# A change to a kernel

A Trainium2 kernel in raw Bass. Each change is traced through the code before it is run; then its result is given, and at the end why.

## The inputs

From the reference program:

~~~python
D_MODEL = 1024
BATCH = 1
SEQ = 256
DEPTH = 1
D_MIX = D_MODEL
N_MIXERS = 4
GROUP_W = D_MIX // N_MIXERS
CONF_KERNEL = 31
CONF_GROUPS = 4
GN_EPS = 1e-5
SCONV_KERNEL = 3
ATT_HEADS = 4
HEAD_DIM = GROUP_W // ATT_HEADS
MOBA_BLOCK = 256
MOBA_TOP_K = 3
Q_BLOCK = 128
LRU_BLOCKS = 4
LRU_BLOCK_W = GROUP_W // LRU_BLOCKS
LRU_CONV = 4
LRU_C = 8.0
D_FF = 4 * D_MODEL
RMS_EPS = 1e-6
CONF_COLS = 2 * GROUP_W
SC_COLS = 3 * GROUP_W
ATT_COLS = 3 * GROUP_W
LRU_COLS = 2 * GROUP_W
IN_COLS = CONF_COLS + SC_COLS + ATT_COLS + LRU_COLS
DEPTH_2 = 2
N_META = 16
N_A_LAYERS = DEPTH_2 // 2
N_B_LAYERS = DEPTH_2 - N_A_LAYERS
POOL_WINDOWS = (2, 4, 8, 16)
POOL_GROUP = D_MODEL // len(POOL_WINDOWS)
SB_HEADS = 16
SB_HEAD_DIM = D_MODEL // SB_HEADS
PEER_HEADS = 8
PEER_N_KEYS = 128
PEER_N_EXPERTS = PEER_N_KEYS * PEER_N_KEYS
PEER_TOPK = 16
PEER_QUERY_DIM = 256
PEER_HALF = PEER_QUERY_DIM // 2
PEER_CHUNK = 16
EPS = 1e-6
_drawn_inputs = setup_inputs
def setup_inputs(seed=0):
    out = dict(first_inputs(seed))
    for name, value in second_inputs(seed + 1).items():
        if name != "x":
            out[name + "_2"] = value
    return out
def setup_inputs(seed=0):
    import zlib
    import numpy as np
    out = dict(_drawn_inputs(seed))
    spreads = {}
    factors = {'conf_dw_b': 2.699,
     'conf_gn_b': 4.446,
     'lru_ba': 8.0,
     'lru_bx': 8.0,
     'norm_mix_2': 6.02,
     'norm_ffn_2': 3.685,
     'kv_norm_2': 6.039,
     'k_norm_2': 8.0,
     'q_norm_2': 8.0}
    for name, (base, spread) in spreads.items():
        noise = np.random.default_rng([zlib.crc32(name.encode()), seed]).standard_normal(out[name].shape)
        drawn = base * np.exp(spread * noise) if base else spread * noise
        out[name] = __import__('jax').numpy.asarray(drawn.astype(out[name].dtype))
    for name, factor in factors.items():
        out[name] = (out[name] * factor).astype(out[name].dtype)
    return out
~~~

## The kernel

This version passes the check below. Parts that the changes do not touch are left out, as marked.

~~~python
import math
from contextlib import ExitStack
import concourse.bass as bass
from concourse import mybir
F32, BF16 = mybir.dt.float32, mybir.dt.bfloat16
I32, U32 = mybir.dt.int32, mybir.dt.uint32
ALU = mybir.AluOpType
ACT = mybir.ActivationFunctionType
X = mybir.AxisListType.X
P = 128
BANK = 512
D = 1024
KD = D // P
T = 256
NT = T // P
META = 16
L = META + T
GW = 256
NC = GW // P
DFF = 4096
CHUNK = 512
FT = CHUNK // P
CONF_K, SC_K, LRU_K = 31, 3, 4
ATT_H, HD = 4, 64
LRU_C = 8.0
EPS, GN_EPS = 1e-6, 1e-5
PH, KEYS, TOPK = 8, 128, 16
EXPERTS = KEYS * KEYS
RING = 8
RING_W = 6
DEEP = 4
NEG = -1.0e30
MASKED = -3.0e38
POOL_GROUPS = 4
V_CONF = 0
V_SC = V_CONF + CONF_K * NC
V_LRUW = V_SC + SC_K * NC
V_DWB = V_LRUW + LRU_K * NC
V_GNG, V_GNB, V_LRUB, V_BA, V_BX, V_LAM = (V_DWB + NC * i for i in range(1, 7))
V_CHAN = V_LAM + NC
G_PREMIX, G_PREMLP, G_MIX0, G_KV, G_MIX1 = (V_CHAN + KD * i for i in range(5))
V_GAIN = 5 * KD
V_K = V_CHAN + V_GAIN
V_Q = V_K + 1
VECS = V_Q + 1
def program(nc, x, pre_mix_g, w_in, conf_dw_w, conf_dw_b, conf_gn_g, conf_gn_b, sconv_w, lru_conv_w,
# ... lines 47 to 50 left out
    with ctx:
        def sb(name, shape, dt=F32):
            return ctx.enter_context(nc.sbuf_tensor(name, shape, dt))
        named, count = {}, {}
        def S(name):
            if name not in named:
                named[name] = nc.alloc_semaphore(name=name)
                count[name] = 0
            return named[name]
# ... lines 60 to 69 left out
        W = 16912
        big = sb("big", [P, W + 16384])
        h = sb("residual", [P, 3, D])
        hn = sb("normed", [P, NT, D])
        ua = sb("ua", [P, 18 * 256])
        sc = sb("sc", [P, 17 * 256])
        gb = sb("gain_rows", [P, 2, D])
        vec = sb("vectors", [P, VECS])
# ... lines 78 to 110 left out
        ps = ctx.enter_context(nc.psum_tensor("ps", [P, 8 * BANK], F32))
        def bank(b, n=1):
            return ps[:, BANK * b:BANK * (b + n)]
        def cut(ap, lo, a, b):
            return ap[:, lo:lo + a * b].rearrange("p (a b) -> p a b", a=a)
        win = [cut(big, 4096 * c, KD, CHUNK) for c in range(5)]
        wout = cut(big, 5 * 4096, KD, D)
        tail = 28672
        alibi = cut(big, tail, ATT_H, 384)
        soft = cut(big, tail + 1536, ATT_H, 384)
        bd = big[:, tail + 3072:tail + 3584].rearrange("p (w c n) -> p w c n", w=2, c=NC)
        alibi_i = big[:, tail + 3584:tail + 3968].bitcast(I32)
        probs_t = cut(big, 0, ATT_H, 384)
        r_s, i_s, a_s, th_s, b_s = (cut(big, 1536 + 512 * i, NC, T) for i in range(5))
        sg, ub, uc, uq, uk, uv, gg, xc, gd = (cut(ua, 512 * i, NC, T) for i in range(9))
        zpad = cut(sc, 0, NC, CONF_K - 1 + T)
        spad = cut(sc, 572, NC, SC_K - 1 + T)
        xpad = cut(sc, 1088, NC, LRU_K - 1 + T)
        conv = cut(sc, 1606, NC, T)
        ht = cut(sc, 2118, KD, T)
        yt = hn[:, :, :].rearrange("p t (a n) -> p (t a) n", n=T)
        tmp = sc[:, 0:2048].rearrange("p (t n) -> p t n", t=NT)
        lam = [lam_s[:, NC * i:NC * (i + 1)] for i in range(6)]
        vrows = gb[:, 1, 0:P]
        grows = gb[:, 1, P:2 * P]
        w1b = [cut(big, 4096, KD, CHUNK), cut(big, 8192, KD, CHUNK)]
        w2b = [cut(big, 12288, FT, D), cut(big, 0, FT, D)]
        h2t = cut(ua, 0, KD, T)
        relu = cut(sc, 0, 2, T)
        act2 = cut(sc, 512, 4, T)
        KV0 = META + P
        keys_t0 = gb[:, :, :].rearrange("p a (j n) -> p (a j) n", n=KEYS)
        hnt = cut(big, 6144, KD, L)
        pooled = cut(big, 13312, KD, L)
        poolw = cut(big, 4096, 2 * POOL_GROUPS, GW)
        scale_row, ffn0_row = big[:, 12288:13312], big[:, 0:1024]
        ffn0_rows = big[:, 9344:10368]
        q_rows = [ua[:, 1024 + 256 * i:1280 + 256 * i] for i in range(2)]
        q_cols = [ua[:, 1536 + 256 * i:1792 + 256 * i] for i in range(2)]
        band, before = cut(ua, 2048, POOL_GROUPS, P), cut(ua, 2560, POOL_GROUPS, META)
        meta_before, meta_band = (cut(ua[0:META], 2624 + 64 * i, POOL_GROUPS, META) for i in range(2))
        hnm = ua[0:META, 2752:2752 + D]
        meta_t, meta_pooled = (cut(ua, 3776 + P * i, KD, META) for i in range(2))
        spread = ua[0:META, 4032:4032 + P]
        meta_poolw = hn[:, :, :].rearrange("p t (a n) -> p (t a) n", n=GW)
        meta_keys = hn[:, :, :].rearrange("p t (j n) -> p (t j) n", n=KEYS)
        meta_scale, meta_gain = gb[0:META, 0, :], sc[0:META, 1536:1536 + D]
        meta_rows = sc[0:META, 2560:2560 + D]
        meta_bank, meta_banks = bank(6), bank(6, 2)
        UP_BANKS = 2
        meta_q = sc[:, 3584:3584 + BANK]
        HEAD = P + META
        q_meta = cut(big, W + 2048, 2, PH * HEAD)
        meta_x, meta_sum = big[:, W + 4608:W + 4608 + D], big[:, W + 5632:W + 5632 + D]
        meta_ring = [big[:, W + 8192 + D * i:W + 8192 + D * (i + 1)] for i in range(RING)]
        scores = cut(sc, 0, 2 * PH + 1, 256)
        wq_peer = cut(big, W, KD, 2 * D)
        unseen, seen = big[:, 16512:16512 + L], big[:, 16784:16784 + P]
        ring_w = [big[:, W + D * i:W + D * (i + 1)] for i in range(RING_W)]
        kv_in = [cut(big, W + 6144, KD, META + P), cut(big, W + 6144, KD, P)]
        att_y = cut(big, W + 6144, KD, P)
        raw, sq, rows_n = (big[:, W + 7296 + D * i:W + 7296 + D * (i + 1)] for i in range(3))
        raw_m, kn_m = (big[0:HD, W + 10368 + BANK * i:W + 10368 + BANK * (i + 1)] for i in range(2))
        rows_m = big[0:META, W + 10368:W + 11392]
        Z = (META + P, L)
        tanh = [cut(big, W + 10368, 4, z) for z in Z]
        keep = [cut(big, W + 11456, 4, z + 1) for z in Z]
        wt = cut(big, W + 12548, 2, 4 * P)
        q_in = cut(big, W + 12548, KD, P)
# ... lines 180 to 182 left out
        v_meta = gb[0:META, 1, :]
        keys_t1 = cut(sc, 0, 2 * PH, KEYS)
        ring_at = [8320, 10368, 12416, 14464, 2048, 4096, 0]
        early_slot, late_slot = hn[:, :, :].rearrange("p t d -> p (t d)"), big[:, W + 14336:W + 16384]
        X_TILES = [(P, t, META + P * t) for t in range(NT)]
        META_TILE = (META, NT, 0)
        def normed(t):
            return (ffn0_rows, hn[:, 1, :])[t]
        def tile_banks(t):
            return bank(2 * t, 2)
        def act_squares(act, rows, t, tag, scratch):
            step(act, nc.scalar.activation(scratch[0:rows], h[0:rows, t, :], ACT.Square,
                                           accum_out=stats[0:rows, t:t + 1]), "act_order")
            act_root_mean(act, rows, t, tag)
# ... lines 197 to 202 left out
        def ffn0_transposes(pe, t):
            pe.wait_ge(S("ffn0_normed"), t + 1)
            for k in range(KD):
                last = nc.tensor.transpose(bank(4 * t + k // 4)[:, P * (k % 4):P * (k % 4 + 1)],
                                           normed(t)[:, P * k:P * (k + 1)], ident[:])
            last.then_inc(S("ffn0_t"), 1)
        def ffn0_transposes_out(dve, t):
            at = first_column(t)
            dve.wait_ge(S("ffn0_t"), t + 1)
            for j in range(2):
                nc.vector.tensor_copy(hnt[:, 4 * j:4 * j + 4, at:at + P], cut(bank(4 * t + j), 0, 4, P))\
                    .then_inc(S("ffn0_t_out"), 1)
        QUADS = 4
        TOK = P // QUADS
        def tile_units(layer, t):
            return [(layer, t, g, half) for g in range(QUADS) for half in range(2)]
        UNITS = tile_units(0, 0) + tile_units(0, 1) + tile_units(1, 0) + tile_units(1, 1)
        L0_UNITS = 16
        META_UNIT = len(UNITS)
        SPLIT, SLOTS = TOPK * L0_UNITS, TOPK * len(UNITS)
        SLOT_MOVES = 7 * TOPK
        def first_column(t):
            return META + P * t
        def opens_group(u):
            return u == 0 or UNITS[u][:3] != UNITS[u - 1][:3]
        def closes_group(u):
            return u + 1 == len(UNITS) or opens_group(u + 1)
        def group_of(u):
            return sum(opens_group(i) for i in range(u + 1)) - 1
# ... lines 232 to 239 left out
        def loaded(n):
            return S(f"pair{n % RING}_loaded{n // SPLIT}")
        def loads_of(n):
            return 16 * (n % SPLIT // RING + 1)
        rows_x = bank(2, 2)
        def ffn0_norm(dve, t):
            dve_inverse_rms(dve, t, P, t, "ffn0")
            step(dve, nc.vector.scalar_tensor_tensor(normed(t), h[:, t, :], stats[:, 9 + t:10 + t], ffn0_row,
                                                     ALU.mult, ALU.mult), "ffn0_normed")
        def queries_pe(pe, u):
            _, t, g, half = UNITS[u]
            at = first_column(t) + TOK * g
            if u >= 2:
                pe.wait_ge(S("q_rows_out"), u - 1)
            for k in range(KD):
                for j in range(QUADS):
                    cols = D * half + 256 * j
                    last = nc.tensor.matmul(bank(4 + u % 2)[TOK * j:TOK * (j + 1), 0:256], hnt[:, k, at:at + TOK],
                                            wq_peer[:, k, cols:cols + 256], start=(k == 0), stop=(k == KD - 1))
            last.then_inc(S("q_rows_done"), 1)
        def queries_act(act, u):
            act.wait_ge(S("q_rows_done"), u + 1)
            if u >= 2:
                act.wait_ge(S("q_t"), u - 1)
            nc.scalar.activation(q_rows[u % 2], bank(4 + u % 2)[:, 0:256], ACT.Copy).then_inc(S("q_rows_out"), 1)
        def query_columns_pe(pe, u):
            pe.wait_ge(S("q_rows_out"), u + 1)
            if u >= 1:
                pe.wait_ge(S("q_out"), u)
            for p in range(2):
                last = nc.tensor.transpose(bank(6)[:, P * p:P * (p + 1)], q_rows[u % 2][:, P * p:P * (p + 1)], ident[:])
            last.then_inc(S("q_t"), 1)
        def query_columns_act(act, u):
            act.wait_ge(S("q_t"), u + 1)
            if u >= 2:
                act.wait_ge(S("ffn0_scores_done"), u - 1)
            nc.scalar.activation(q_cols[u % 2], bank(6)[:, 0:256], ACT.Copy).then_inc(S("q_out"), 1)
        def scores0_pe(pe, u):
            half = UNITS[u][3]
            pe.wait_ge(S("q_out"), u + 1)
            if u >= 1:
                pe.wait_ge(S("ffn0_scores_out"), u)
            for j in range(QUADS):
                for p in range(2):
                    last = nc.tensor.matmul(bank(7)[TOK * j:TOK * (j + 1), P * p:P * (p + 1)],
                                            q_cols[u % 2][:, P * p + TOK * j:P * p + TOK * (j + 1)],
                                            keys_t0[:, 2 * (QUADS * half + j) + p, :], start=True, stop=True)
            last.then_inc(S("ffn0_scores_done"), 1)
        def scores0_act(act, u):
            act.wait_ge(S("ffn0_scores_done"), u + 1)
            nc.scalar.activation(scores[:, u, :], bank(7)[:, 0:256], ACT.Copy).then_inc(S("ffn0_scores_out"), 1)
        FIRST = 4
        def peer_head_pe(pe):
            pe.wait_ge(S("ffn0_t_out"), 2)
            pe.wait_ge(S("peer_wq0_loaded"), 32)
            queries_pe(pe, 0)
            query_columns_pe(pe, 0)
            pe.wait_ge(S("keys0_loaded"), 16)
            scores0_pe(pe, 0)
            queries_pe(pe, 1)
            query_columns_pe(pe, 1)
            scores0_pe(pe, 1)
            pe.wait_ge(S("h1"), 2)
            unit_rows(pe, 0)
            queries_pe(pe, 2)
            queries_pe(pe, 3)
            for u in range(2, FIRST):
                query_columns_pe(pe, u)
                scores0_pe(pe, u)
            ffn0_transposes(pe, 1)
        def peer_head_act(act):
            act.wait_ge(S("h1"), 1)
            act_squares(act, P, 0, "ffn0", ua[:, 0:D])
            queries_act(act, 0)
            query_columns_act(act, 0)
            scores0_act(act, 0)
            act.wait_ge(S("h1"), 2)
            act_squares(act, P, 1, "ffn0", sc[:, 1024:2048])
            queries_act(act, 1)
            query_columns_act(act, 1)
            scores0_act(act, 1)
            queries_act(act, 2)
            queries_act(act, 3)
            for u in range(2, FIRST):
                query_columns_act(act, u)
                scores0_act(act, u)
        def late_queries_pe(pe, x):
            u = FIRST + x
            if x == 0:
                pe.wait_ge(S("ffn0_t_out"), 4)
            if FIRST <= u - 2 < L0_UNITS:
                scores0_pe(pe, u - 2)
            if FIRST <= u - 1 < L0_UNITS:
                query_columns_pe(pe, u - 1)
            if u < L0_UNITS:
                queries_pe(pe, u)
        def late_queries_act(act, x):
            u = FIRST + x
            if FIRST <= u - 2 < L0_UNITS:
                scores0_act(act, u - 2)
            if FIRST <= u - 1 < L0_UNITS:
                query_columns_act(act, u - 1)
            if u < L0_UNITS:
                queries_act(act, u)
        META_SCORES = 16
        def score_slot(u):
            return u if u < L0_UNITS else META_SCORES if u == META_UNIT else PH + u % PH
        def scores_ready(dve, u):
            if u == META_UNIT:
                return
            if u < L0_UNITS:
                dve.wait_ge(S("ffn0_scores_out"), u + 1)
            else:
                _, t, _, half = UNITS[u]
                dve.wait_ge(S("f_scores_out"), 2 * t + half + 1)
        def route(dve, u, stage):
            v = nc.vector
            meta = u == META_UNIT
            at, layer = (0, 0) if meta else (u % DEEP, UNITS[u][0])
            row = 2.0 if meta else 1.0
            w0, w1, w2 = (work[:, i, :] for i in range(3))
            square = [P, TOPK, TOPK]
            def done(instruction):
                dve.drain()
            def top16(values, index, source, rest):
                done(v.max(values[:, 0:8], source))
                done(v.max_index(index[:, 0:8], values[:, 0:8], source))
                done(v.match_replace(rest, values[:, 0:8], source, MASKED))
                done(v.max(values[:, 8:16], rest))
                done(v.max_index(index[:, 8:16], values[:, 8:16], rest))
            if stage < 2:
                if stage == 0:
                    scores_ready(dve, u)
                part = slice(P * stage, P * (stage + 1))
                top16(half_v[:, stage, :], half_i[:, stage, :], scores[:, score_slot(u), part], w1[:, part])
            if stage == 2:
                v.tensor_scalar(half_f[:, 0, :], half_i[:, 0, :], row * KEYS, float(layer * EXPERTS),
                                ALU.mult, ALU.add)
                v.tensor_scalar(half_f[:, 1, :], half_i[:, 1, :], row, None, ALU.mult)
                sums = w2.rearrange("p (i j) -> p i j", i=TOPK)
                done(v.tensor_tensor(sums, half_v[:, 0, :].unsqueeze(2).broadcast_to(square),
                                     half_v[:, 1, :].unsqueeze(1).broadcast_to(square), ALU.add))
                top16(best[:, at, :], best_at[:], w2, w0)
            if stage == 3:
                v.tensor_scalar(neg_best[:, at:at + 1], best[:, at, 0:1], -1.0, None, ALU.mult)\
                    .then_inc(S("meta_best_ready" if meta else "best_ready"), 1)
                v.tensor_scalar(ints[:, 0, :], best_at[:].bitcast(I32), 4, None, ALU.logical_shift_right)
                done(v.tensor_scalar(ints[:, 1, :], best_at[:].bitcast(I32), TOPK - 1, None, ALU.bitwise_and))
                done(v.tensor_copy(pos_f[:], ints[:]))
                both = [P, 2 * TOPK, TOPK]
                flat = work[:, 0:2, :].rearrange("p w (i j) -> p (w i) j", i=TOPK)
                halves = work[:, 0:2, :].rearrange("p w (i j) -> p w i j", i=TOPK)
                done(v.tensor_tensor(flat, pos_f[:, :, :].rearrange("p w i -> p (w i)").unsqueeze(2).broadcast_to(both),
                                     iota16[:].unsqueeze(1).broadcast_to(both), ALU.is_equal))
                done(v.tensor_tensor(halves, halves, half_f[:, :, :].unsqueeze(2).broadcast_to([P, 2, TOPK, TOPK]), ALU.mult))
                done(v.tensor_reduce(picked[:, :, :].rearrange("p w i -> p (w i)"), flat, X, ALU.add))
                if meta:
                    done(v.tensor_tensor(expert[:, 0, :], picked[:, 0, :], picked[:, 1, :], ALU.add))
                    done(v.tensor_scalar(picked[:, 0, :], picked[:, 0, :], 1.0, None, ALU.add))
                    done(v.tensor_tensor(expert[:, 1, :], picked[:, 0, :], picked[:, 1, :], ALU.add)
                         .then_inc(S("meta_experts_ready"), 1))
                    return
                if u >= DEEP:
                    slots_done(dve, "v_used", TOPK * (u - DEEP + 1))
                done(v.tensor_tensor(expert[:, at, :], picked[:, 0, :], picked[:, 1, :], ALU.add)
                     .then_inc(S("experts_ready"), 1))
        EARLY = {(0, 0): (1, (2,)), (0, 1): (1, (3,)), (0, 2): (2, (0,)), (0, 3): (2, (1,)), (1, 0): (2, (2,)),
                 (1, 1): (2, (3,)), (1, 2): (3, (0, 1)), (1, 3): (3, (2,)), (2, 0): (3, (3,)), (2, 1): (4, (0, 1)),
                 (2, 2): (4, (2,)), (2, 3): (4, (3,))}
        LATE = {(15, 0): (16, (0, 1, 2)), (15, 1): (16, (3,)), (15, 3): (17, (0, 1)), (16, 0): (17, (2,)), (16, 1): (17, (3,)),
                (16, 2): (18, (0, 1)), (16, 3): (18, (2, 3)), (22, 3): (24, (0, 1)), (23, 0): (24, (2, 3)),
                (23, 2): (25, (0, 1)), (23, 3): (25, (2, 3))}
        def routes_at(dve, s, j):
            placed_by_hand = {u for u, _ in EARLY.values()} | {u for u, _ in LATE.values()}
            regular = (j,) if s + 2 < len(UNITS) and s + 2 not in placed_by_hand else ()
            u, stages = EARLY.get((s, j)) or LATE.get((s, j)) or (s + 2, regular)
            for stage in stages:
                route(dve, u, stage)
        def meta_gpsimd(pool):
            rows = peer_uv.rearrange("l e (w d) -> (l e w) d", w=2)
            for n in range(2 * TOPK):
                if n == 0:
                    pool.wait_ge(S("meta_experts_ready"), 1)
                if n >= RING:
                    pool.wait_ge(S("meta_row_used"), n - RING + 1)
                nc.gpsimd.indirect_dma_start(
                    out=meta_ring[n % RING], out_offset=None, in_=rows,
                    in_offset=bass.IndirectOffsetOnAxis(ap=expert[:, n // TOPK, n % TOPK:n % TOPK + 1], axis=0))\
                    .then_inc(S(f"meta_row{n % RING}_loaded"), 16)
        def peer_gpsimd(pool):
            rows = peer_uv.rearrange("l e d -> (l e) d")
            for n in range(SLOTS):
                if n % TOPK == 0:
                    pool.wait_ge(S("experts_ready"), n // TOPK + 1)
                if n == 6:
                    pool.wait_ge(S("ffn0_normed"), 2)
                if n == RING - 1:
                    pool.wait_ge(S("ffn0_t"), 2)
                if n == SLOT_MOVES + RING - 1:
                    pool.wait_ge(S("q_rows_done"), L0_UNITS)
                if n >= RING:
                    slots_done(pool, "v_used", n - RING + 1)
                nc.gpsimd.indirect_dma_start(
                    out=pair_row(n), out_offset=None, in_=rows,
                    in_offset=bass.IndirectOffsetOnAxis(ap=expert[:, n // TOPK % DEEP, n % TOPK:n % TOPK + 1], axis=0))\
                    .then_inc(loaded(n), 16)
        def unit_rows(pe, u):
            _, t, g, _ = UNITS[u]
            at = first_column(t) + TOK * g
            if u:
                slots_done(pe, "dots_done", TOPK * u)
            for k in range(KD):
                to = bank(2 + k // 4)[:, P * (k % 4):P * (k % 4 + 1)]
                for j in range(QUADS):
                    last = nc.tensor.matmul(to[TOK * j:TOK * (j + 1), :], hnt[:, k, at:at + TOK], ident[:],
                                            start=True, stop=True)
            last.then_inc(S("rows_ready"), 1)
        def slot_value(pe, n):
            u, k = n // TOPK, n % TOPK
            group = group_of(u)
            acc = bank(group % 2)
            opens, closes = opens_group(u), closes_group(u)
            if k == 0 and opens and group >= 2:
                pe.wait_ge(S("tile_out"), group - 1)
            slots_done(pe, "weights_ready", n + 1)
            for half in range(2):
                r = 2 * TOK * (k % 2) + TOK * half
                last = nc.tensor.matmul(acc[r:r + TOK, :], placed[:, n % RING, :],
# ... lines 468 to 485 left out
        def gates_of(dve, u):
            v = nc.vector
            at = u % DEEP
            dve.wait_ge(S("gates_exp"), u + 1)
            v.reciprocal(gate_sum[:, at:at + 1], gate_sum[:, at:at + 1])
            dve.drain()
            v.tensor_scalar(gate[:, at, :], gate[:, at, :], gate_sum[:, at:at + 1], None, ALU.mult)\
                .then_inc(S("gates_ready"), 1)
            if u >= 2:
                slots_done(dve, "weights_ready", TOPK * (u - 1))
        def slot_weight(act, n):
            a = nc.scalar
            u, k = n // TOPK, n % TOPK
            to = placed[:, n % RING, :]
            slots_done(act, "dots_done", n + 1)
            if n >= RING:
                slots_done(act, "v_used", n - RING + 1)
            a.activation(to, sel32[:], ACT.Gelu, scale=dots[:, u % 2, k:k + 1])
            if k == 0:
                act.wait_ge(S("gates_ready"), u + 1)
            act.drain()
            a.activation(to, to, ACT.Copy, scale=gate[:, u % DEEP, k:k + 1]).then_inc(S(f"weights_ready{UNITS[u][0]}"), 1)
        def add_group(dve, u):
            v = nc.vector
            _, t, g, _ = UNITS[u]
            group = group_of(u)
            slots_done(dve, "v_used", TOPK * (u + 1))
            for par in range(2):
                for half in range(2):
                    r = 2 * TOK * par + TOK * half
                    to = h[TOK * g:TOK * (g + 1), t, BANK * half:BANK * (half + 1)]
                    last = v.tensor_tensor(to, to, bank(group % 2)[r:r + TOK, :], ALU.add)
                dve.drain()
            last.then_inc(S("tile_out"), 1)
        def peer_vector(dve):
            v = nc.vector
            for stage in range(4):
                route(dve, 0, stage)
            ffn0_norm(dve, 1)
            for stage in range(2):
                route(dve, 1, stage)
            gates_of(dve, 0)
            ffn0_transposes_out(dve, 1)
            units = len(UNITS)
            for s in range(units):
                for j in range(4):
                    ahead = j == 0 and s > 0 and opens_group(s)
                    if ahead:
                        routes_at(dve, s, j)
                    dots_of(dve, s, range(4 * j, 4 * j + 4))
                    if j == 1 and s >= 1 and closes_group(s - 1):
                        add_group(dve, s - 1)
                    if not ahead:
                        routes_at(dve, s, j)
                    for t in range(NT):
                        attend_dve(dve, t, 4 * s + j - ATTEND[t])
                    if j == 3 and s + 1 < units:
                        gates_of(dve, s + 1)
            add_group(dve, units - 1)
        def peer_scalar(act):
            units = len(UNITS)
            gates_exp(act, 0)
            for s in range(units):
                for j in range(4):
                    x = 4 * s + j
                    for q in range(4):
                        slot_weight(act, 4 * x + q)
                        if q == 1:
                            late_queries_act(act, x)
                            for t in range(NT):
                                attend_act(act, t, x - ATTEND[t])
                        if q == 3:
                            for t in range(NT):
                                attend_y_act(act, t, x - ATTEND[t])
                        if (j, q) == (3, 0) and s + 1 < units:
                            gates_exp(act, s + 1)
        def peer_tensor(pe):
            units = len(UNITS)
            for s in range(units):
                for j in range(4):
                    x = 4 * s + j
                    late_queries_pe(pe, x)
                    for q in range(4):
                        for t in range(NT):
                            for piece in ((0, 1), (2, 3), (4,), ())[q]:
                                attend_pe(pe, t, x - ATTEND[t], piece)
                        if (j, q) == (3, 3) and s + 1 < units and opens_group(s + 1):
                            unit_rows(pe, s + 1)
                        slot_value(pe, 4 * x + q)
        ATTEND = (34, 66)
        AT_Q, AT_QT = 2, 5
        AT_K, AT_KT, AT_V = 4, 7, 6
        AT_LOOP = (9, 8)
        AFTER = 4
        CHUNKS = 48
        ONE = {"a_normed": 2, "a_t": 2, "a_inputs": 5, "a_raw": 2, "a_sums": 2, "a_roots": 2, "a_scaled": 2, "a_qt": 2,
# ... lines 582 to 584 left out
        C_Q, C_K, C_V, C_O, C_P = 0, 8, 16, 24, 32
        def share(at, i):
            return range(4 * (i - at), 4 * (i - at) + 4) if 0 <= i - at < 2 else range(0)
        def attend_tiles(t):
            return [X_TILES[0], META_TILE] if t == 0 else [X_TILES[1]]
        def product_done(engine, t, chunk):
            engine.wait_ge(S("w_used"), CHUNKS * t + chunk + KD)
# ... lines 592 to 968 left out
        with nc.Block(no_gpsimd_drain=True) as block:
            @block.sync
            def _(sp):
# ... lines 972 to 1002 left out
                for c in range(2):
                    sp.dma_start(w1b[c], w1_v[:, :, CHUNK * c:CHUNK * (c + 1)]).then_inc(S(f"w1_{c}_loaded"), 16)
                sp.dma_start(w2b[0], w2_v[:, 0:FT, :]).then_inc(S("w2_0_loaded"), 16)
                sp.wait_ge(S("vectors_t"), 1)
                sp.dma_start(gb[:, 1, :], post_mlp_g[0].partition_broadcast(P)).then_inc(S("gain1_loaded"), 16)
            @block.gpsimd
            def _(pool):
                g = nc.gpsimd
                def const(instruction):
                    step(pool, instruction, "constants_ready")
                const(g.memset(ident[:], 0.0))
                const(g.affine_select(out=ident[:], in_=ident[:], compare_op=ALU.not_equal, fill=1.0, base=0,
                                      pattern=[[-1, P]], channel_multiplier=1))
                const(g.memset(zpad[:, :, 0:CONF_K - 1], 0.0))
                const(g.memset(spad[:, :, 0:SC_K - 1], 0.0))
                const(g.memset(xpad[:, :, 0:LRU_K - 1], 0.0))
                const(g.memset(zeros[:], 0.0))
                const(g.memset(group_mean[:], 0.0))
                const(g.memset(bd, 0.0))
                for i in range(2):
                    const(g.memset(group_mean[HD * i:HD * (i + 1), HD * i:HD * (i + 1)], 1.0 / HD))
                const(g.iota(alibi_i[:, 0:P], [[-1, P]], base=0, channel_multiplier=1))
                const(g.iota(alibi_i[:, P:384], [[-1, T]], base=P, channel_multiplier=1))
                for a in range(ATT_H):
                    const(g.tensor_copy(alibi[:, a, :], alibi_i))
                    const(g.tensor_scalar(alibi[:, a, :], alibi[:, a, :], -(2.0 ** (-8.0 * (a + 1) / ATT_H)), None,
                                          ALU.mult))
                    for lo, n, base in ((0, P, 0), (P, T, P)):
                        const(g.affine_select(out=alibi[:, a, lo:lo + n], in_=alibi[:, a, lo:lo + n],
                                              compare_op=ALU.is_ge, fill=NEG, base=base, pattern=[[-1, n]],
                                              channel_multiplier=1))
                const(g.iota(ratio_i[:], [[1, META]], base=1, channel_multiplier=0))
                const(g.iota(iota16_i[:], [[1, TOPK]], base=0, channel_multiplier=0))
                const(g.memset(eps_col[:], EPS))
# ... lines 1037 to 1297 left out
                for t in range(NT):
                    pe.wait_ge(S("x1_normed"), t + 1)
                    for k in range(KD):
                        last = m.transpose(bank(4 + 2 * t + k // 4)[:, P * (k % 4):P * (k % 4 + 1)],
                                           hn[:, t, P * k:P * (k + 1)], ident[:])
                    last.then_inc(S("x1_t"), 1)
        forget({"gain0_loaded", "gain1_loaded", "meta_loaded", "w1_0_loaded", "w1_1_loaded", "w2_0_loaded", "h2_t", "dve_order"})
        CHUNKS_MLP, STEPS_MLP = DFF // CHUNK, DFF // P
        AWAKE = 16
        with nc.Block() as block:
            @block.sync
            def _(sp):
                w1_v = mlp_w1[0].rearrange("(k p) n -> p k n", p=P)
                w2_v = mlp_w2[0].rearrange("(f p) n -> p f n", p=P)
                wq_v = peer_wq[0].rearrange("(k p) n -> p k n", p=P)
                pool_v = pool_w[0].rearrange("g (k p) n -> p (g k) n", p=P)
                sp.dma_start(meta_poolw, pool_v).then_inc(S("meta_poolw_loaded"), 16)
                sp.dma_start(meta_scale, pool_scale[0].partition_broadcast(META)).then_inc(S("meta_gains_loaded"), 16)
                sp.dma_start(meta_gain, norm_ffn[0].partition_broadcast(META)).then_inc(S("meta_gains_loaded"), 16)
                sp.dma_start(w2b[1], w2_v[:, FT:2 * FT, :]).then_inc(S("w2_1_loaded"), 16)
                sp.dma_start(wq_peer, wq_v).then_inc(S("peer_wq0_loaded"), 16)
                sp.wait_ge(S("meta_mixed"), 1)
                sp.dma_start(meta_keys.rearrange("p j n -> p (j n)"), peer_keys[0]).then_inc(S("meta_keys_loaded"), 16)
                for c in range(2, CHUNKS_MLP):
                    b = c % 2
                    sp.wait_ge(S("up_done"), FT * (c - 1))
                    sp.dma_start(w1b[b], w1_v[:, :, CHUNK * c:CHUNK * (c + 1)]).then_inc(S(f"w1_{b}_loaded"), 16)
                    sp.wait_ge(S("down_done"), FT * c)
                    sp.dma_start(w2b[b], w2_v[:, FT * c:FT * (c + 1), :]).then_inc(S(f"w2_{b}_loaded"), 16)
                sp.wait_ge(S("meta_summed"), 1)
                sp.dma_start(wq_peer, wq_v).then_inc(S("peer_wq0_loaded"), 16)
                sp.wait_ge(S("up_done"), DFF // P - FT)
                sp.dma_start(poolw, pool_v).then_inc(S("pool_w_loaded"), 16)
                sp.wait_ge(S("down_done"), DFF // P)
                sp.dma_start(scale_row, pool_scale[0].partition_broadcast(P)).then_inc(S("scale_loaded"), 16)
                sp.wait_ge(S("down_done"), DFF // P + FT)
                sp.dma_start(ffn0_row, norm_ffn[0].partition_broadcast(P)).then_inc(S("ffn0_gain_loaded"), 16)
                sp.wait_ge(S("x2"), NT)
                sp.dma_start(gb[:, :, :].rearrange("p a n -> p (a n)"), peer_keys[0]).then_inc(S("keys0_loaded"), 16)
                sp.wait_ge(S("ffn0_scores_done"), L0_UNITS)
                sp.dma_start(gb[:, 0, :], norm_ffn[1].partition_broadcast(P)).then_inc(S("gain0_loaded"), 16)
                kv_v, p_v = w_kv.rearrange("(k p) n -> k p n", p=P), peer_wq[1].rearrange("(k p) n -> k p n", p=P)
                q_v, o_v = (w[0].rearrange("(k p) n -> k p n", p=P) for w in (w_q, w_o))
                for c in range(NT * CHUNKS):
                    n, k = c % CHUNKS // KD, c % KD
                    if c == RING_W:
                        sp.wait_ge(S("experts_ready"), PH)
                        sp.dma_start(sc[:, 0:2 * PH * KEYS], peer_keys[1]).then_inc(S("keys1_loaded"), 16)
                    if c >= RING_W:
                        sp.wait_ge(S("w_used"), c - RING_W + 1)
                    src = (q_v[k], kv_v[k, :, 0:D], kv_v[k, :, D:2 * D], o_v[k], p_v[k, :, 0:D], p_v[k, :, D:2 * D])[n]
                    sp.dma_start(ring_w[c % RING_W], src).then_inc(S(f"w{c % RING_W}_loaded"), 16)
                out_v = out[0].rearrange("(t p) d -> p t d", p=P)
                for t in range(NT):
                    for g in range(QUADS):
                        r = slice(TOK * g, TOK * (g + 1))
                        sp.wait_ge(S("tile_out"), QUADS * (NT + t) + g + 1)
                        sp.dma_start(out_v[r, t, :], h[r, t, :]).then_inc(S("out_stored"), 16)
                sp.wait_ge(S("out_stored"), 16 * NT * QUADS)
            @block.gpsimd
            def _(pool):
                g = nc.gpsimd
                def band_step(instruction):
                    step(pool, instruction, "bands_ready")
                def band_tables(tables):
                    for i in range(POOL_GROUPS):
                        w = 2 ** (i + 1)
                        for to, cols, own, apart in tables:
                            band_step(g.memset(to[:, i, :], 1.0 / w))
                            if own:
                                band_step(g.affine_select(out=to[:, i, :], in_=to[:, i, :], compare_op=ALU.is_ge, fill=0.0,
                                                          base=0, pattern=[[1, cols]], channel_multiplier=-1))
                            band_step(g.affine_select(out=to[:, i, :], in_=to[:, i, :], compare_op=ALU.is_ge, fill=0.0,
                                                      base=w - 1 - apart, pattern=[[-1, cols]], channel_multiplier=1))
                band_tables([(meta_band, META, True, 0)])
                band_tables([(band, P, True, 0), (before, META, False, P), (meta_before, META, False, META)])
                for i in range(POOL_GROUPS):
                    band_step(g.affine_select(out=band[:, i, :], in_=band[:, i, :], compare_op=ALU.not_equal,
                                              fill=2.0 ** -(i + 1) - 1.0, base=0, pattern=[[-1, P]], channel_multiplier=1))
                step(pool, g.memset(unseen, 0.0), "masks_ready")
                step(pool, g.affine_select(out=unseen[:, L - P:], in_=unseen[:, L - P:], compare_op=ALU.is_gt, fill=1.0,
                                           base=0, pattern=[[-1, P]], channel_multiplier=1), "masks_ready")
                step(pool, g.memset(seen, 1.0), "masks_ready")
                step(pool, g.affine_select(out=seen, in_=seen, compare_op=ALU.is_gt, fill=0.0,
                                           base=0, pattern=[[-1, P]], channel_multiplier=1), "masks_ready")
                step(pool, g.memset(half_col[:], 0.5), "masks_ready")
                pool.wait_ge(S("meta_q_done"), 1)
                g.memset(q_meta, 0.0).then_inc(S("q_meta_zeroed"), 1)
                meta_gpsimd(pool)
                peer_gpsimd(pool)
            @block.scalar
            def _(act):
                a = nc.scalar
                act.wait_ge(S("meta_loaded"), 16)
                act_squares(act, META, NT, "pool", ua[:, 2752:2752 + D])
                act.sem_inc(S("up_bank_free"), UP_BANKS)
                def meta_act(q):
                    if q == 4:
                        act.wait_ge(S("meta_h1"), 1)
                        act_squares(act, META, NT, "meta", sc[:, 3328:3328 + D])
                    if q == 12:
                        act.wait_ge(S("meta_x_done"), 1)
                        a.activation(meta_x, meta_banks, ACT.Copy).then_inc(S("meta_x"), 1)
                    if q == 13:
                        act.wait_ge(S("meta_best_ready"), 1)
                        a.activation(gate[:, 0, :], best[:, 0, :], ACT.Exp, bias=neg_best[:, 0:1],
                                     accum_out=gate_sum[:, 0:1]).then_inc(S("meta_exp"), 1)
                    if q == 19:
                        act.wait_ge(S("meta_row_used"), TOPK)
                        a.activation(weight[:], dots[:, 0, :], ACT.Gelu).then_inc(S("meta_gelu"), 1)
                    if q == 20:
                        step(act, a.activation(stats[:, 5:6], eps_col[:], ACT.Sqrt), "act_order")
                for q in range(STEPS_MLP):
                    act.wait_ge(S("up_done"), q + 1)
                    a.activation(relu[:, q % 2, :], bank(4 + q % UP_BANKS)[:, 0:T], ACT.Relu).then_inc(S("up_bank_free"), 1)
                    act.drain()
                    act.wait_ge(S("down_done"), q + 1)
                    a.activation(act2[:, q % FT, :], relu[:, q % 2, :], ACT.Square).then_inc(S("hidden_ready"), 1)
                    act.drain()
                    meta_act(q)
                act.wait_ge(S("mlp_done"), 1)
                for t in range(NT):
                    step(act, a.activation(sc[:, 3072:3072 + D], bank(2 * t, 2), ACT.Square, accum_out=stats[:, t:t + 1]),
                         "act_order")
                    act_root_mean(act, P, t, "m")
                for t in range(NT):
                    act.wait_ge(S("x2"), t + 1)
                    act_squares(act, P, t, "pool", ua[:, 0:D])
                peer_head_act(act)
                peer_scalar(act)
            @block.vector
            def _(dve):
                v = nc.vector
                step(dve, v.tensor_copy(iota16[:], iota16_i[:]), "dve_order")
# ... lines 1432 to 1434 left out
                step(dve, v.tensor_copy(ratio[:, 0, :], ratio_i[:]), "dve_order")
# ... lines 1436 to 1443 left out
                step(dve, v.tensor_tensor(meta_band, meta_band, ratio[0:META], ALU.mult), "dve_order")
# ... lines 1445 to 1447 left out
                def pool_norm(n, rows, t, to):
                    dve_inverse_rms(dve, n, rows, t, "pool")
                    step(dve, v.tensor_scalar(to, h[0:rows, t, :], stats[0:rows, 9 + t:10 + t], None, ALU.mult), "pool_normed")
                def scaled(t):
# ... lines 1452 to 1456 left out
                def pooled_out(t, j):
# ... lines 1458 to 1460 left out
                    v.tensor_tensor(pooled[:, 4 * j:4 * j + 4, at:at + P], cut(bank(6 + j), 0, 4, P), gain, ALU.mult)\
                        .then_inc(S("pooled"), 1)
                def add_mixed(t):
                    dve.wait_ge(S("mixed"), t + 1)
                    step(dve, v.tensor_tensor(tmp[:, t, :], tile_banks(t), scale_row, ALU.mult), "dve_order")
                    step(dve, v.tensor_tensor(h[:, t, :], h[:, t, :], tmp[:, t, :], ALU.add), "h1")
                meta_h = h[0:META, NT, :]
                pool_norm(0, META, NT, hnm)
# ... lines 1469 to 1473 left out
                step(dve, v.tensor_tensor(meta_rows, meta_banks[0:META], meta_scale, ALU.mult), "dve_order")
# ... lines 1475 to 1501 left out
                dve.wait_ge(S("meta_exp"), 1)
                step(dve, v.reciprocal(gate_sum[:, 0:1], gate_sum[:, 0:1]), "dve_order")
                step(dve, v.tensor_scalar(gate[:, 0, :], gate[:, 0, :], gate_sum[:, 0:1], None, ALU.mult), "dve_order")
                dve.wait_ge(S("meta_gelu"), 1)
                step(dve, v.tensor_tensor(weight[:], weight[:], gate[:, 0, :], ALU.mult), "dve_order")
                for k in range(TOPK):
                    n = TOPK + k
                    dve.wait_ge(S(f"meta_row{n % RING}_loaded"), 16 * (n // RING + 1))
                    row, scale = meta_ring[n % RING], weight[:, k:k + 1]
                    if k:
                        dve.wait_ge(S("meta_row_used"), n)
                        last = v.scalar_tensor_tensor(meta_sum, row, scale, meta_sum, ALU.mult, ALU.add)
                    else:
                        last = v.tensor_scalar(meta_sum, row, scale, None, ALU.mult)
                    last.then_inc(S("meta_row_used"), 1)
                dve.wait_ge(S("meta_summed"), 1)
                step(dve, v.tensor_tensor(meta_h, meta_h, meta_banks[0:META], ALU.add), "meta_out")
                dve.wait_ge(S("gain1_loaded"), 16)
                scaled(0)
                added(0)
                scaled(1)
                pool_norm(1, P, 0, hn[:, 0, :])
                added(1)
                pooled_out(0, 0)
                pool_norm(2, P, 1, hn[:, 1, :])
                pooled_out(0, 1)
                dve.wait_ge(S("scale_loaded"), 16)
                add_mixed(0)
                pooled_out(1, 0)
                pooled_out(1, 1)
                dve.wait_ge(S("ffn0_gain_loaded"), 16)
                ffn0_norm(dve, 0)
                ffn0_transposes_out(dve, 0)
                add_mixed(1)
                peer_vector(dve)
            @block.tensor
            def _(pe):
                m = nc.tensor
                def seed(b, start):
                    return m.matmul(cut(bank(b), 0, 4, P), zeros[:], zeros[:].unsqueeze(1).broadcast_to([P, 4, P]),
                                    start=start, stop=not start)
                for b in range(4):
                    last = seed(b, True)
                last.then_inc(S("down_done"), FT)
                pe.wait_ge(S("h2_t"), 4)
                def up(q):
                    c = q // FT
                    if q % FT == 0:
                        pe.wait_ge(S(f"w1_{c % 2}_loaded"), 16 * (c // 2 + 1))
                    pe.wait_ge(S("up_bank_free"), q + 1)
                    for k in range(KD):
                        last = m.matmul(bank(4 + q % UP_BANKS)[:, 0:T], w1b[c % 2][:, k, P * (q % FT):P * (q % FT + 1)],
                                        h2t[:, k, :], start=(k == 0), stop=(k == KD - 1))
                    last.then_inc(S("up_done"), 1)
                def down(q):
                    c = q // FT
                    if q % FT == 0:
                        pe.wait_ge(S(f"w2_{c % 2}_loaded"), 16 * (c // 2 + 1))
                    pe.wait_ge(S("hidden_ready"), q + 1)
                    for t in range(NT):
                        for half in range(2):
                            last = m.matmul(bank(2 * t + half), act2[:, q % FT, P * t:P * (t + 1)],
                                            w2b[c % 2][:, q % FT, BANK * half:BANK * (half + 1)],
                                            start=False, stop=False)
                    last.then_inc(S("down_done"), 1)
                def meta_pe(q):
                    if q == 1:
                        pe.wait_ge(S("meta_band_ready"), 1)
# ... lines 1570 to 1635 left out
                def pool_sums(t):
                    for k in range(KD):
                        cols = slice(P * k, P * (k + 1))
                        to = bank(6 + k // 4)[:, P * (k % 4):P * (k % 4 + 1)]
                        last = m.matmul(to, hn[:, t, cols], band[:, k // 2, :], start=(t > 0), stop=(t == 0 and k % 4 == 3))
                        if t:
                            last = m.matmul(to[:, 0:META], hn[:, 0, cols], before[:, k // 2, :], start=False, stop=True)
                        if k == 3:
                            last.then_inc(S("pool_done"), 1)
                    last.then_inc(S("pool_done"), 1)
                def pool_products(t):
                    at = first_column(t)
                    for g in range(POOL_GROUPS):
                        pe.wait_ge(S("pooled"), 2 * t + g // 2 + 1)
                        for k in range(2):
                            last = m.matmul(tile_banks(t)[:, GW * g:GW * (g + 1)], pooled[:, 2 * g + k, at:at + P],
                                            poolw[:, 2 * g + k, :], start=(k == 0), stop=(k == 1))
                    last.then_inc(S("mixed"), 1)
                pe.wait_ge(S("bands_ready"), 11 * POOL_GROUPS)
                pe.wait_ge(S("meta_out"), 1)
                for b in range(6, 8):
                    seed(b, True)
                pool_meta()
                for _ in range(AWAKE):
                    m.matmul(cut(bank(4), 0, 4, P), zeros[:], zeros[:].unsqueeze(1).broadcast_to([P, 4, P]),
                             start=True, stop=True)
                pe.wait_ge(S("pool_normed"), 2)
                pool_sums(0)
                pe.wait_ge(S("pool_w_loaded"), 16)
                pool_products(0)
                pe.wait_ge(S("pool_normed"), 3)
                pool_sums(1)
                ffn0_transposes(pe, 0)
                pool_products(1)
                peer_head_pe(pe)
                peer_tensor(pe)
_INS = ["x", "pre_mix_g", "w_in", "conf_dw_w", "conf_dw_b", "conf_gn_g", "conf_gn_b", "sconv_w", "lru_conv_w",
        "lru_conv_b", "lru_wa", "lru_ba", "lru_wx", "lru_bx", "lru_lam", "w_out", "post_mix_g", "pre_mlp_g", "mlp_w1",
        "mlp_w2", "post_mlp_g", "meta_tokens_2", "norm_mix_2", "norm_ffn_2", "pool_w_2", "pool_scale_2", "kv_norm_2",
        "w_kv_2", "k_norm_2", "w_q_2", "q_norm_2", "w_o_2", "peer_wq_2", "peer_keys_2", "peer_uv_2"]
def kernel(**inputs):
    import numpy as np
    import concourse.bacc as bacc
    from concourse.bass_utils import run_bass_kernel_spmd
    nc = bacc.Bacc("TRN2", target_bir_lowering=False, num_devices=1)
    arrays, args = {}, []
    for name in _INS:
        if name == "peer_uv_2":
            a = np.concatenate([np.asarray(inputs["peer_u_2"]), np.asarray(inputs["peer_v_2"])], axis=2)
        else:
            a = np.asarray(inputs[name])
        if name == "peer_keys_2":
            a = a.transpose(0, 4, 1, 2, 3).reshape(a.shape[0], P, 2 * PH * KEYS)
        a = np.ascontiguousarray(a)
        arrays[f"in_{name}"] = a
        args.append(nc.dram_tensor(f"in_{name}", a.shape, mybir.dt.from_np(a.dtype), kind="ExternalInput").ap())
    args.append(nc.dram_tensor("out", (1, T, D), F32, kind="ExternalOutput").ap())
    program(nc, *args)
    return run_bass_kernel_spmd(nc, [arrays], core_ids=[0]).results[0]["out"]
~~~

## The check

Each version is built for the chip and then run in the instruction-level simulator with its race detector on. The run must end, and the outputs must be finite and agree with the reference within bounds. A version can fail by a data race, a semaphore race, a deadlock, NaN or inf, wrong values, a read of memory that it has not written, or a refusal by the build. The simulator fills memory that was never written with NaN and refuses most reads of bytes that still belong to an earlier tile. The race detector takes semaphore waits and drains, with what follows from them, as order. Queue order serves between TensorE's matmuls and transposes, except in the row-tile case below; on another engine it does not order a compute instruction's write after an earlier compute instruction's read, whatever the distance. It also counts as data races, when nothing orders them, two engines on one PSUM bank and 32-partition quadrant, reads included; two matmuls from different row tiles of one tiling mode into one bank and quadrant; and two Pool instructions in which different Q7 cores both read or both write the same 16 partitions, the cores being counted from each operand's start partition. A wait on an engine's compute instruction covers its earlier compute instructions. Most reads of SBUF or PSUM bytes last written under another tensor's name are refused, padding included.

## Change 1, to the kernel above

~~~diff
--- before.py
+++ after.py
@@ -143,7 +143,7 @@
         hnt = cut(big, 6144, KD, L)
         pooled = cut(big, 13312, KD, L)
         poolw = cut(big, 4096, 2 * POOL_GROUPS, GW)
-        scale_row, ffn0_row = big[:, 12288:13312], big[:, 0:1024]
+        scale_row, ffn0_row = big[:, 2048:3072], big[:, 0:1024]
         ffn0_rows = big[:, 9344:10368]
         q_rows = [ua[:, 1024 + 256 * i:1280 + 256 * i] for i in range(2)]
         q_cols = [ua[:, 1536 + 256 * i:1792 + 256 * i] for i in range(2)]
@@ -289,23 +289,24 @@
             act.wait_ge(S("ffn0_scores_done"), u + 1)
             nc.scalar.activation(scores[:, u, :], bank(7)[:, 0:256], ACT.Copy).then_inc(S("ffn0_scores_out"), 1)
         FIRST = 4
-        def peer_head_pe(pe):
+        def peer_head_pe(pe, other_tile):
             pe.wait_ge(S("ffn0_t_out"), 2)
             pe.wait_ge(S("peer_wq0_loaded"), 32)
             queries_pe(pe, 0)
             query_columns_pe(pe, 0)
             pe.wait_ge(S("keys0_loaded"), 16)
             scores0_pe(pe, 0)
+            other_tile()
             queries_pe(pe, 1)
             query_columns_pe(pe, 1)
             scores0_pe(pe, 1)
-            pe.wait_ge(S("h1"), 2)
-            unit_rows(pe, 0)
             queries_pe(pe, 2)
             queries_pe(pe, 3)
             for u in range(2, FIRST):
                 query_columns_pe(pe, u)
                 scores0_pe(pe, u)
+            pe.wait_ge(S("h1"), 2)
+            unit_rows(pe, 0)
             ffn0_transposes(pe, 1)
         def peer_head_act(act):
             act.wait_ge(S("h1"), 1)
@@ -313,13 +314,13 @@
             queries_act(act, 0)
             query_columns_act(act, 0)
             scores0_act(act, 0)
-            act.wait_ge(S("h1"), 2)
-            act_squares(act, P, 1, "ffn0", sc[:, 1024:2048])
             queries_act(act, 1)
             query_columns_act(act, 1)
             scores0_act(act, 1)
             queries_act(act, 2)
             queries_act(act, 3)
+            act.wait_ge(S("h1"), 2)
+            act_squares(act, P, 1, "ffn0", sc[:, 1024:2048])
             for u in range(2, FIRST):
                 query_columns_act(act, u)
                 scores0_act(act, u)
@@ -431,6 +432,10 @@
             for n in range(SLOTS):
                 if n % TOPK == 0:
                     pool.wait_ge(S("experts_ready"), n // TOPK + 1)
+                if n == 2:
+                    pool.wait_ge(S("mixed"), 2)
+                if n == 4:
+                    pool.wait_ge(S("h1"), 2)
                 if n == 6:
                     pool.wait_ge(S("ffn0_normed"), 2)
                 if n == RING - 1:
@@ -517,14 +522,15 @@
                     last = v.tensor_tensor(to, to, bank(group % 2)[r:r + TOK, :], ALU.add)
                 dve.drain()
             last.then_inc(S("tile_out"), 1)
-        def peer_vector(dve):
+        def peer_vector(dve, other_tile):
             v = nc.vector
             for stage in range(4):
                 route(dve, 0, stage)
-            ffn0_norm(dve, 1)
+            other_tile()
             for stage in range(2):
                 route(dve, 1, stage)
             gates_of(dve, 0)
+            ffn0_norm(dve, 1)
             ffn0_transposes_out(dve, 1)
             units = len(UNITS)
             for s in range(units):
@@ -1328,9 +1334,8 @@
                 sp.dma_start(wq_peer, wq_v).then_inc(S("peer_wq0_loaded"), 16)
                 sp.wait_ge(S("up_done"), DFF // P - FT)
                 sp.dma_start(poolw, pool_v).then_inc(S("pool_w_loaded"), 16)
-                sp.wait_ge(S("down_done"), DFF // P)
+                sp.wait_ge(S("down_done"), DFF // P + FT)
                 sp.dma_start(scale_row, pool_scale[0].partition_broadcast(P)).then_inc(S("scale_loaded"), 16)
-                sp.wait_ge(S("down_done"), DFF // P + FT)
                 sp.dma_start(ffn0_row, norm_ffn[0].partition_broadcast(P)).then_inc(S("ffn0_gain_loaded"), 16)
                 sp.wait_ge(S("x2"), NT)
                 sp.dma_start(gb[:, :, :].rearrange("p a n -> p (a n)"), peer_keys[0]).then_inc(S("keys0_loaded"), 16)
@@ -1532,8 +1537,7 @@
                 dve.wait_ge(S("ffn0_gain_loaded"), 16)
                 ffn0_norm(dve, 0)
                 ffn0_transposes_out(dve, 0)
-                add_mixed(1)
-                peer_vector(dve)
+                peer_vector(dve, lambda: add_mixed(1))
             @block.tensor
             def _(pe):
                 m = nc.tensor
@@ -1666,8 +1670,7 @@
                 pe.wait_ge(S("pool_normed"), 3)
                 pool_sums(1)
                 ffn0_transposes(pe, 0)
-                pool_products(1)
-                peer_head_pe(pe)
+                peer_head_pe(pe, lambda: pool_products(1))
                 peer_tensor(pe)
 _INS = ["x", "pre_mix_g", "w_in", "conf_dw_w", "conf_dw_b", "conf_gn_g", "conf_gn_b", "sconv_w", "lru_conv_w",
         "lru_conv_b", "lru_wa", "lru_ba", "lru_wx", "lru_bx", "lru_lam", "w_out", "post_mix_g", "pre_mlp_g", "mlp_w1",
~~~

### Trace

**Step 1, the hunks in order.**
- `scale_row` moves from `big[:, 12288:13312]` to `big[:, 2048:3072]`.
- `peer_head_pe` gains `other_tile()` after `scores0_pe(pe, 0)`. The `h1` wait and `unit_rows(pe, 0)` (banks 2, 3) move behind units 2 and 3.
- `peer_head_act`: the wait for `h1` 2 and the tile 1 squares (scratch `sc[:, 1024:2048]`) move behind `queries_act(act, 3)`.
- `peer_gpsimd`: new waits, `mixed` 2 at n=2 and `h1` 2 at n=4.
- `peer_vector`: `other_tile()` runs after route 0; `ffn0_norm(dve, 1)` moves behind `gates_of(dve, 0)`.
- Sync: the `scale_row` load now waits for `down_done` 36 instead of 32.
- The callers pass `add_mixed(1)` and `pool_products(1)` as lambdas.

**Step 2, the new place of `scale_row`.** Who last used `big[2048:3072]`? `w2b[1]` is `cut(big, 0, FT, D)`, words 0 to 4096, used by odd chunks, the last being chunk 7. `down_done` gets 4 from the seeds and 1 per `down(q)`, so 32 trips end at 36. `DFF // P + FT` is 32+4=36, which is every `down`. `ffn0_row` at 0:1024 is disjoint. The reads in `add_mixed` follow `dve.wait_ge(S("scale_loaded"), 16)`. At 32 only chunks 0 to 6 would have finished, so the moved wait is the one this location needs. The write is ordered.

**Step 3, gathers against data still live.** `pair_row` is partly left out; `ring_at = [8320, 10368, 12416, 14464, 2048, 4096, 0]` and a row of 2048 words give the ranges. What can tile 1 still need when gathers begin, now that `experts_ready` 1 precedes `add_mixed(1)`?
- Slot 0, 8320:10368, holds `ffn0_rows` (9344:10368), read by `ffn0_transposes(pe, 0)`. That read precedes `ffn0_t_out` 2, the queries of unit 0, its scores, and route 0, hence `experts_ready` 1. `hnt` ends at 6144+2176=8320, just outside.
- Slot 1, 10368:12416, would have met the old `scale_row` at 12288; now it meets nothing of tile 1.
- Slots 2 and 3, 12416:16512, meet `pooled` (13312:15488). Its last reader is `pool_products(1)`, whose final matmul raises `mixed` to 2, and n=2 waits for that.
- Slot 4, 2048:4096, meets the new `scale_row`. The last reader is the first operation of `add_mixed(1)`; the second raises `h1` to 2, awaited at n=4.
- Slot 5, 4096:6144, is `poolw`, covered by `mixed` 2 from n=2.
- Slot 6, 0:2048, holds `ffn0_row`; n=6 waits for `ffn0_normed` 2, which follows its last read.
- Slot 7 is `hn`: n=7 waits for `ffn0_t` 2, after the transposes of `normed(1)`; `pool_sums(1)` is earlier on TensorE.

All eight destinations are free when issued; later trips wait on `v_used` as before.

**Step 4, PSUM banks 6 and 7 without the earlier `pooled` 4 wait.** `pool_products(1)` used to wait for `pooled` 4 ahead of `query_columns_pe(pe, 0)` (bank 6) and `scores0_pe(pe, 0)` (bank 7). Can these now strike `pooled_out(1, j)`, which reads `bank(6 + j)`? `peer_head_pe` opens with `pe.wait_ge(S("ffn0_t_out"), 2)`. Those increments come from `ffn0_transposes_out(dve, 0)`, issued after `pooled_out(1, 1)` on VectorE, and a wait on an engine's compute instruction covers its earlier compute instructions. The first wait closes it.

**Step 5, banks 2 and 3.** `pool_products(1)` writes `bank(2, 2)`, `add_mixed(1)` reads it after `mixed` 2, then `unit_rows(pe, 0)` overwrites it. In between TensorE writes banks 4 to 7 only. The `h1` wait moved together with `unit_rows` and still stands directly before it. The Trainium skill's PSUM page says that a `first_mm` clears written bits across the whole bank in its quadrants; in `pool_products` each 256-column group ends with k=1 before the next group starts, so no open sum is lost. All operands span K=128, so no different row tiles arise.

**Step 6, banks 4 and 5.** `ffn0_transposes(pe, 1)` writes banks 4 and 5, last read by `queries_act` 2 and 3. `query_columns_pe(pe, 3)` waits for `q_rows_out` 4 beforehand. `queries_pe(pe, 4)` follows `ffn0_t_out` 4 in `late_queries_pe`. No collision follows.

**Step 7, `sc` on ScalarE and VectorE.** The score of unit 1 now may be written before `h1` 2. It occupies words 256:512, inside `tmp[:, 0, :]`, whose reader is `add_mixed(0)`; ScalarE waits for `h1` 1 first. `add_mixed(1)` uses `tmp[:, 1, :]`, words 1024:2048, disjoint from scores 0 to 3. The squares scratch at 1024:2048 is written after the relocated `h1` 2. Unit 4's score, at 1024:1280, comes later, in `peer_scalar` on the same engine.

Does any route read that range early? Route 0 and route 1 read words 0:512 only.

**Step 8, the VectorE neighbours.** Route 0 ends in `done(...)`, a drain, before `add_mixed(1)`, whose operations go through `step` (left out). `ffn0_norm(dve, 1)` writes `hn[:, 1, :]`, last read by `pool_sums(1)`; the `mixed` 2 wait covers that. It follows `gates_of`, whose last write is `gate`, a separate buffer. `dve_inverse_rms` is left out; its tag order, tile 0 then 1, is the same on both engines.

**Step 9, can the new order deadlock?**
- VectorE: `ffn0_transposes_out(0)`, then route 0 waits for `ffn0_scores_out` 1.
- ScalarE gives that after `h1` 1, `q_rows_done` 1, `q_t` 1. TensorE gives those after `ffn0_t_out` 2, `peer_wq0_loaded` 32 and `keys0_loaded`, none needing tile 1's addition.
- TensorE then runs `pool_products(1)`; `pooled` 4 is already reached. `mixed` 2 frees `add_mixed(1)`, which raises `h1` to 2.
- ScalarE does units 1 to 3's queries without VectorE: `queries_act(3)` needs `q_t` 2, which `query_columns_pe(pe, 1)` raises earlier. `queries_pe(pe, 3)` needs `q_rows_out` 2. Then `h1` 2, squares, units 2 and 3's columns and scores, `gates_exp(act, 0)`.
- VectorE: route 1 stages need `ffn0_scores_out` 2; `gates_of(0)` needs `gates_exp` 1, then `ffn0_norm(1)` raises `ffn0_normed` to 2.
- TensorE meanwhile finishes units 2 and 3 before its `h1` wait, runs `unit_rows(0)`, and `ffn0_transposes(1)` waits for `ffn0_normed` 2; `ffn0_t` 2 frees `ffn0_transposes_out(1)`, and then the dots.

Pool's waits, `mixed` 2, `h1` 2, `ffn0_normed` 2, `ffn0_t` 2, are met in that order without any `v_used`. No cycle exists.

**Step 10, semaphore counts.** `mixed` rises once per `pool_products`, on one engine; `h1` once per `add_mixed`. A wait for 2 is unambiguous. `down_done` reaches 36, so the sync wait ends.

**Step 11, forecast.** No fault was found. The riskiest new access is the gather of slot 4 over the moved `scale_row`; `pool.wait_ge(S("h1"), 2)` at n=4 closes it, as `mixed` 2 at n=2 closes `pooled`. The remaining doubt lies in the left-out helpers `step`, `pair_row` and `dve_inverse_rms`. The version should pass.

Verdict before the run: it passes the check (chance of passing: 88 in 100).

### Result

The version passed the check. It also gave the right result on a Trainium2 chip.

## Why change 1 passed

A near version failed with a data race:

~~~text
RaceCondition: Single-core race (core 0)
WRITE(big) without proper synchronization with prior op READ(big) which is DVE instruction #312, but this WRITE is only synchronized with DVE instructions through #311. The current op is SDMA packets on SWDGE queue 0 (qPoolDynamic) engines 0,1,2,3,4,5,6,7,8,9,10,11,12,13,14,15 (#33 on engine 0).
Prior Instruction I-7055 : DVE TensorTensor wait:S[mixed]>=2 out=[dt.float32@sc_set+1024:[[4352, 128], [1, 1024]]] in=[dt.float32@ps_set+1024:[[4096, 128], [1, 1024]], dt.float32@big_set+12288:[[33296, 128], [1, 1024]]] op=AluOpType.mult  update:S[dve_order]++1
[cut]
~~~

From that version to this one:

~~~diff
--- before.py
+++ after.py
@@ -144,5 +144,5 @@
         pooled = cut(big, 13312, KD, L)
         poolw = cut(big, 4096, 2 * POOL_GROUPS, GW)
-        scale_row, ffn0_row = big[:, 12288:13312], big[:, 0:1024]
+        scale_row, ffn0_row = big[:, 2048:3072], big[:, 0:1024]
         ffn0_rows = big[:, 9344:10368]
         q_rows = [ua[:, 1024 + 256 * i:1280 + 256 * i] for i in range(2)]
@@ -433,4 +433,8 @@
                 if n % TOPK == 0:
                     pool.wait_ge(S("experts_ready"), n // TOPK + 1)
+                if n == 2:
+                    pool.wait_ge(S("mixed"), 2)
+                if n == 4:
+                    pool.wait_ge(S("h1"), 2)
                 if n == 6:
                     pool.wait_ge(S("ffn0_normed"), 2)
@@ -1331,7 +1335,6 @@
                 sp.wait_ge(S("up_done"), DFF // P - FT)
                 sp.dma_start(poolw, pool_v).then_inc(S("pool_w_loaded"), 16)
-                sp.wait_ge(S("down_done"), DFF // P)
+                sp.wait_ge(S("down_done"), DFF // P + FT)
                 sp.dma_start(scale_row, pool_scale[0].partition_broadcast(P)).then_inc(S("scale_loaded"), 16)
-                sp.wait_ge(S("down_done"), DFF // P + FT)
                 sp.dma_start(ffn0_row, norm_ffn[0].partition_broadcast(P)).then_inc(S("ffn0_gain_loaded"), 16)
                 sp.wait_ge(S("x2"), NT)
~~~

The change lets the first peer gathers start while tile 1's mixing is unfinished: route 0, and so `experts_ready` 1, now comes before `add_mixed(1)`. The gathers write rows of `big` that tile 1 still reads.

The near version kept `scale_row` at `big[:, 12288:13312]` and had no wait at n=2 or n=4. Its message names the read: DVE instruction #312, a `TensorTensor` with `wait:S[mixed]>=2` and operand `big_set+12288`, the multiplication in `add_mixed(1)`. The write is a packet of `qPoolDynamic`, synchronized with DVE only through #311. With starts 8320, 10368, 12416 and rows of 2048 words, gather n=1, 10368:12416, is the first to meet the old row, at 12288:12416, and gather n=2, 12416:14464, meets the rest, 12416:13312; the message does not print the gather's address.

Here `scale_row` lies at 2048:3072, the start of slot 4. `add_mixed(1)` multiplies by it, then its second operation raises `h1` to 2, and `pool.wait_ge(S("h1"), 2)` precedes gather 4. `pool.wait_ge(S("mixed"), 2)` protects `pooled` and `poolw` from gathers 2, 3 and 5. The `down_done` wait of 36 keeps the new row off `w2b[1]`. The deciding rule, from the check and the message, is that a gather's write needs a wait covering another engine's earlier read of the same bytes.

The trace in hindsight. The forecast was right. Step 3 decided it, matching each gather destination with its last tile 1 reader. Its ranges recount: 12416:16512 meets `pooled` 13312:15488, `hnt` ends at 8320, and slot 4 covers the new `scale_row`. Step 2's total of 36 holds: 4 from the seeds plus 32. Step 3 rested on `pair_row`, whose definition is left out whole and not in part as the step says, and step 8 on `step` and `dve_inverse_rms`; the pass settles these doubts for the simulator, and the right chip result is a separate run. The near version's race supports the slot map that step 3 took from `ring_at`.

To carry over. When gathers into a reused buffer may start earlier relative to other work, list each gather's destination range, find the last reader on each engine of every tensor it covers, and check that the issuing queue waits, directly or through other engines' waits, on a semaphore raised by that read or by a later compute instruction of the same engine.
